# A change to a kernel

A Trainium2 kernel in Tile. Each change is traced through the code before it is run; then its result is given, and at the end why.

## The inputs

From the reference program:

~~~python
D_MODEL = 2048
BATCH = 1
SEQ = 512
DEPTH = 1
N_META = 16
ATTN_WIDTH = D_MODEL // 2
CONV_WIDTH = D_MODEL - ATTN_WIDTH
HEAD_DIM = 128
N_ATTN_HEADS = ATTN_WIDTH // HEAD_DIM
CONV_K = 3
D_FF = -(-(8 * D_MODEL) // (3 * 256)) * 256
Q_BLOCK = 128
IN_COLS = 3 * ATTN_WIDTH + 3 * CONV_WIDTH
EPS = 1e-6
kernel_name = "hymba_stickbreak_shortconv_swiglu"
_drawn_inputs = setup_inputs
def setup_inputs(seed: int = 0) -> dict:
    key = jax.random.key(seed)
    ks = jax.random.split(key, 16)
    f32 = jnp.float32
    def gain(k, shape):
        return 1.0 + 0.02 * jax.random.normal(k, shape, f32)
    return {
        "x": jax.random.normal(ks[0], (BATCH, SEQ, D_MODEL), f32),
        "meta_tokens": jax.random.normal(ks[1], (N_META, D_MODEL), f32),
        "g_mix": gain(ks[2], (DEPTH, D_MODEL)),
        "w_in": jax.random.normal(ks[3], (DEPTH, D_MODEL, IN_COLS), f32) * D_MODEL ** -0.5,
        "g_q": gain(ks[4], (DEPTH, HEAD_DIM)),
        "g_k": gain(ks[5], (DEPTH, HEAD_DIM)),
        "conv_w": jax.random.normal(ks[6], (DEPTH, CONV_K, CONV_WIDTH), f32) * CONV_K ** -0.5,
        "g_attn_out": gain(ks[7], (DEPTH, ATTN_WIDTH)),
        "g_conv_out": gain(ks[8], (DEPTH, CONV_WIDTH)),
        "w_out": jax.random.normal(ks[9], (DEPTH, D_MODEL, D_MODEL), f32) * D_MODEL ** -0.5,
        "g_ffn": gain(ks[10], (DEPTH, D_MODEL)),
        "w_gate": jax.random.normal(ks[11], (DEPTH, D_MODEL, D_FF), f32) * D_MODEL ** -0.5,
        "w_up": jax.random.normal(ks[12], (DEPTH, D_MODEL, D_FF), f32) * D_MODEL ** -0.5,
        "w_down": jax.random.normal(ks[13], (DEPTH, D_FF, D_MODEL), f32) * D_FF ** -0.5,
    }
def setup_inputs(seed=0):
    import zlib
    import numpy as np
    out = dict(_drawn_inputs(seed))
    spreads = {}
    factors = {'g_q': 8.0, 'g_k': 8.0, 'g_attn_out': 5.297, 'g_conv_out': 5.618, 'g_ffn': 5.113}
    for name, (base, spread) in spreads.items():
        noise = np.random.default_rng([zlib.crc32(name.encode()), seed]).standard_normal(out[name].shape)
        drawn = base * np.exp(spread * noise) if base else spread * noise
        out[name] = __import__('jax').numpy.asarray(drawn.astype(out[name].dtype))
    for name, factor in factors.items():
        out[name] = (out[name] * factor).astype(out[name].dtype)
    return out
~~~

## The kernel

This version passes the check below. Parts that the changes do not touch are left out, as marked.

~~~python
import math
from contextlib import ExitStack, nullcontext
import concourse.bass as bass
import concourse.tile as tile
from concourse import mybir
from concourse.masks import make_identity
from concourse._compat import with_exitstack
F32 = mybir.dt.float32
F32R = mybir.dt.float32r
AF = mybir.ActivationFunctionType
ALU = mybir.AluOpType
PSUM = bass.MemoryType.PSUM
P = 128
D = 2048
SEQ = 512
META = 16
L = META + SEQ
HEADS = 8
FF = 5632
KT = D // P
FT = FF // P
CHUNKS = (4, 6, 6, 6)
T2 = SEQ // 2
EPS = 1e-6
Q0 = [0, 112, 240, 368, 496]
@with_exitstack
def hybrid_layer(ctx: ExitStack, tc: tile.TileContext, xT, w_in, w_out, w_gu, w_down, vecs, out):
    nc = tc.nc
    ve, sc, gp, pe = nc.vector, nc.scalar, nc.gpsimd, nc.tensor
    def open_pool(name, bufs=1, **kw):
        return tc.alloc_tile_pool(name=name, bufs=bufs, reuse_waits="tile", **kw)
    keep = ctx.enter_context(tc.tile_pool(name="keep", bufs=1))
# ... lines 33 to 41 left out
    def t512(cols=SEQ, tag="t", bufs=6):
        n_tmp[0] += 1
        return tmp.tile([P, cols], F32, tag=tag, bufs=bufs, name=f"tmp{n_tmp[0]}")
    def small(name):
        return sm.tile([P, 512], F32, tag="sm", name=name)
    vec = keep.tile([P, 75], F32, name="vec")
# ... lines 48 to 53 left out
    ones = const.tile([P, P], F32, name="ones")
    ve.memset(ones, 1.0)
    one = const.tile([P, 1], F32, name="one")
# ... lines 57 to 60 left out
    ident = const.tile([P, P], F32, name="ident")
# ... lines 62 to 67 left out
    carry = const.tile([P, P], F32R, name="carry")
    ve.tensor_copy(carry, later)
    ve.tensor_copy(carry[0:1, :], ones[0:1, :])
    ones_r = keep.tile([P, P], F32R, name="ones_r")
    ve.tensor_copy(ones_r, ones)
    later_r = const.tile([P, P], F32R, name="later_r")
    ve.tensor_copy(later_r, later)
    gq_s = const.tile([P, 1], F32, name="gq_s")
    ve.tensor_scalar(gq_s, g_q, 1.0 / math.sqrt(P), None, ALU.mult)
    acc_h = hpool.tile([P, SEQ], F32, name="acc_h")
    hpool.tile([P, 24], F32, name="pad_h")
    sw_in = sw.tile([P, 6 * 8 * P], F32, name="sw_in")
    sw_split = sw.tile([P, 6 * 8 * P], F32R, name="sw_split")
    def w_place(t, n, i):
        return t[:, i * n * P : (i + 1) * n * P]
    FIRST = ((0, 2), (2, 4), (4, 8), (8, 12), (12, 16))
    CB = 2
    OUT_TILES = [k + 8 * half for k in range(8) for half in (1, 0)]
# ... lines 86 to 94 left out
    CONV = len(pairs)
    def gate_up(f):
        return 8, [w_gu[n, f, k] for k in range(2) for n in range(2)]
    def two_down(j, n):
        return 2 * n, [
            w_down[4 * j + m : 4 * j + m + 3 : 2, k, :, : n * P].rearrange("t p c -> p t c") for k in range(2) for m in range(2)
        ]
    for f in range(FT):
        pairs.append(gate_up(f))
    k0 = CHUNKS[0]
    for j in range(KT // 4):
        pairs.append(two_down(j, k0))
    for n in CHUNKS[1:]:
        for j in range(KT // 2):
            pairs.append((n, [w_down[2 * j + m, k][:, k0 * P : (k0 + n) * P] for k in range(2) for m in range(2)]))
        k0 += n
    QUADS = ("11", "12", "22", "21")
    SIX = CONV + FT + KT // 4
# ... lines 113 to 119 left out
    S_AHEAD = 2
    READ_FIRST = (1, *range(CONV + 9, CONV + 13), *range(CONV + FT, SIX))
    latest, opened, cast, put_off, behind = [None], [None], [None], [], []
    def load_first(i):
        _, a, b = pieces[i]
        at = w_place(sw_in, 8, 4 - i % 3 * 2 + a // 8)
        raws.append(at[:, a % 8 * P : (a % 8 + b - a) * P])
        src = w_in[(8, 0, 16)[i % 3], a // 8][:, a % 8 * P : (a % 8 + b - a) * P]
        tc.keep_in_program_order(nc.sync.dma_start(raws[i], src))
    def quad_place(i, q):
        m = QUADS.index(q)
        return w_place(sw_in, pairs[i][0], m if i < SIX else (4 * (i - SIX) + m) % 6)
    def load_quad(i, q):
        if i < len(pairs):
            n, srcs = pairs[i]
            quads[i, q] = quad_place(i, q)
            src, dst = srcs[("11", "12", "21", "22").index(q)], quads[i, q]
            if len(src.shape) == 3:
                dst = dst.rearrange("p (t c) -> p t c", t=2)
            nc.sync.dma_start(dst, src)
    def load_wide(g, i):
        if i < len(groups_w[g]):
            wide[g, i] = w_place(sw_in, 8, i % 4)
            return nc.sync.dma_start(wide[g, i], groups_w[g][i])
        load_quad((0, CONV)[g], QUADS[i % 4])
    def load_next(i, q):
        m = QUADS.index(q)
        if i == CONV - 1:
            load_wide(1, m)
        elif i < SIX:
            load_quad(i + 1, q)
            if i + 1 == SIX and m == 3:
                load_quad(SIX + 1, QUADS[0])
        else:
            load_quad(i + 1 + (m + 2) // 4, QUADS[(m + 2) % 4])
# ... lines 155 to 162 left out
        def low():
            latest[0] = ve.tensor_tensor(lo, src, hi.bitcast(F32), ALU.subtract)
# ... lines 165 to 168 left out
    def add_quads(i, name, a, b):
        n = pairs[i][0]
        sums[name] = w_place(sw_in, n, (4 if n == 8 else 6) + ((name == "t3") ^ i % 2))
        return ve.tensor_tensor(sums[name], a, b, ALU.add)
    def add_t3(i, b):
        t3 = add_quads(i, "t3", b["12"], b["22"])
        if i == CONV + 1:
            tc.keep_in_program_order(t3)
        load_next(i, "12")
    def add_last(i, b):
        ve.tensor_tensor(sums["t2"], sums["t2"], b["21"], ALU.add)
        load_next(i, "21")
    FIRST_ORDER = (5, 0, 1, 2, 3, 4, 6)
    def read_first(i):
        return tc.issue_after(opened[0].ins) if i in READ_FIRST else nullcontext()
    def prepare():
        kind, i, s = pieces[len(split_w)]
        with tc.high_priority():
            if kind == "first":
                at = len(split_w)
# ... lines 189 to 207 left out
                    def rest():
                        if i - 1 == CONV:
                            add_quads(i, "t1", b["11"], b["12"])
                        low()
                        load_next(i, "11")
# ... lines 213 to 220 left out
            elif s == 1:
                with read_first(i - 1):
                    split_quad(sums["t1"], n)
                    sums["t2"] = sums["t1"]
                    latest[0] = ve.tensor_tensor(sums["t2"], sums["t2"], b["22"], ALU.add)
                    if not swapped:
                        add_t3(i, b)
# ... lines 228 to 236 left out
            elif s == 4:
                split_quad(sums["t3"], n)
            elif s == 5:
                split_quad(b["21"], n)
                if not swapped:
                    add_last(i, b)
            else:
                if swapped:
                    with tc.issue_after(latest[0].ins):
                        add_last(i, b)
                split_quad(sums["t2"], n)
                if i + 1 == SIX:
                    load_quad(SIX + 1, QUADS[1])
    def next_w():
        ahead = max(min(n_first, used[0] + 6), used[0] + 1 + S_AHEAD)
        if used[0] < n_first:
            ahead = min(ahead, n_first + 1)
        while len(split_w) < min(len(pieces), ahead):
            if n_first < len(split_w) <= n_first + S_AHEAD:
                with tc.issue_after(read_q0[3].ins):
                    prepare()
            else:
                prepare()
        used[0] += 1
        return split_w[used[0] - 1]
    waiting = []
    def after(k_tiles, work):
        waiting.append([k_tiles, work])
    def tick():
        for w in waiting:
            w[0] -= 1
        while any(w[0] <= 0 for w in waiting):
            w = next(w for w in waiting if w[0] <= 0)
            waiting.remove(w)
            w[1]()
    def product_steps(parts, acts, n, k=0):
        last = n - 1
        while k <= last:
            hi, lo = next_w()
            ws = [(hi[:, a : a + P], lo[:, a : a + P]) for a in range(0, hi.shape[-1], P)]
            for n_part, (ps, a, b) in enumerate(parts):
                for i, (wh, wl) in enumerate(ws):
                    ah, al = acts[k + i]
                    if ps.shape[-1] > b - a:
                        pe.matmul(two(ps), wh, n_tiles[k + i][:, :, a:b], start=k + i == 0, stop=k + i == last)
                        pe.matmul(ps[:, : b - a], wl, ah[:, a:b], start=False, stop=k + i == last, skip_group_check=True)
                        if (n_part * len(ws) + i + 1) % len(parts) == 0:
                            tick()
                        continue
                    pe.matmul(ps, wh, ah[:, a:b], start=k + i == 0, stop=False)
                    for w, x in ((wl, ah), (wh, al)) if used[0] <= n_first else ((wh, al), (wl, ah)):
                        pe.matmul(ps, w, x[:, a:b], start=False, stop=k + i == last and x is (al if used[0] <= n_first else ah))
                    if (n_part * len(ws) + i + 1) % len(parts) == 0:
                        tick()
            k += len(ws)
            yield
    def product(parts, acts):
        for _ in product_steps(parts, acts, len(acts)):
            pass
    def split(hi, lo, src, eng=ve):
        return sc.copy(hi, src), eng.tensor_tensor(lo, src, hi.bitcast(F32), ALU.subtract)
    def rsqrt(dst, v, n, y=None, t=None, eng=ve, times=None):
        y = t512(n, "r", 3) if y is None else y
        t = t512(n, "r", 3) if t is None else t
        sc.activation(y[:, :n], v, AF.Ln)
        sc.activation(y[:, :n], y[:, :n], AF.Exp, scale=-0.5)
        last = sc.activation(t[:, :n], y[:, :n], AF.Square)
        if times is not None:
            eng.tensor_tensor(y[:, :n], y[:, :n], times, ALU.mult)
        eng.scalar_tensor_tensor(t[:, :n], t[:, :n], -0.5, v, ALU.mult, ALU.mult)
        return last, eng.scalar_tensor_tensor(dst, t[:, :n], 1.5, y[:, :n], ALU.add, ALU.mult)
    def square_sum(acc, src, first, s=None, eng=gp):
        if first:
            sc.activation(acc, src, AF.Square)
        else:
            s = t512(src.shape[-1], "r", 3)[:, : src.shape[-1]] if s is None else s
            sc.activation(s, src, AF.Square)
            eng.tensor_tensor(acc, acc, s, ALU.add)
    dram = ctx.enter_context(tc.tile_pool(name="dram", bufs=1, space=bass.MemoryType.DRAM))
    accp = open_pool("accp")
    xpool = open_pool("xpool", KT, side="right")
    H = L // 2
    n_tiles = [npool.tile([P, 2, L + 48], F32R, name=f"n{k}")[:, :, 40:] for k in range(KT)]
    n_parts = [[t[:, part] for part in range(2)] for t in n_tiles]
    npool.tile([P, 52], F32, name="pad_n")
    n_hl = []
    accs = [rpool.tile([P, L], F32, name=f"acc_x{i}") for i in range(2)]
    acc = accs[0]
    ms, r, eps_r2, r2 = accs[1], rpool.tile([P, L], F32, name="r"), accs[1], acc
    def x_split():
        ve.tensor_tensor(acc, acc, accs[1], ALU.add)
        with tc.high_priority(1 << 20):
            split(hosts[1][:, 2 * SEQ : 2 * SEQ + L], hosts[0][:, :L], acc)
    def x_scale():
        for a in (0, H):
            ps = small(f"ssx{a}")
            for i, t in enumerate((hosts[1][:, 2 * SEQ + a :], hosts[0][:, a:])):
                pe.matmul(ps[:, :H], ones_r, t[:, :H], start=not i, stop=i == 1)
            ve.tensor_scalar(ms[:, a : a + H], ps[:, :H], 1.0 / D, EPS, ALU.mult, ALU.add)
        rsqrt(r, ms, L)
        gp.tensor_scalar(eps_r2, ms, EPS, 0.0, ALU.mult, ALU.add)
        gp.tensor_tensor(r2, r, r, ALU.mult)
    xts = []
    def load_x(k):
        xts.append(xpool.tile([P, L], F32, tag="xt", name=f"xt{k}"))
        nc.sync.dma_start(xts[k], xT[k])
    def split_x(k):
        nh, nl = (t[:, :L] for t in n_parts[k])
        g = g_mix[:, k : k + 1]
        sc.activation(nh, xts[k], AF.Copy, scale=g)
        ve.scalar_tensor_tensor(nl, xts[k], g, nh.bitcast(F32), ALU.mult, ALU.subtract)
        n_hl.append((nh, nl))
    def square_x(k):
        if k < 2:
            sc.activation(accs[k], xts[k], AF.Square)
        else:
            s = t512(L, "r", 3)
            sc.activation(s, xts[k], AF.Square)
            ve.tensor_tensor(accs[k % 2], accs[k % 2], s, ALU.add)
    def flat(ps):
        return ps.rearrange("p a b -> p (a b)")[:, T2 : T2 + L]
    def parts_of_all(ps):
        return [(ps[:, 0, T2:], 0, T2), (ps[:, 1, : L - T2], T2, L)]
    def side_by_side(ps):
        return [(ps[:, 0, :], 0, T2), (ps[:, 1, : L - T2], T2, L)]
    def add_up(ps):
        low = t512(L, "r", 3)[:, :T2]
        sc.copy(low, ps[:, 0, :T2])
        ve.tensor_tensor(ps[:, 0, T2:], ps[:, 0, T2:], low, ALU.add)
    def two(t):
        return t.rearrange("p (a b) -> p a b", a=2)
    def read_qk(ps, g, cols):
        raw = t512(L, "e", 2)[:, :cols]
        s = t512(L, "e2", 2)[:, :cols]
        sc.activation(s, ps, AF.Square)
        last = sc.activation(raw, ps, AF.Copy, scale=g)
        return raw, s, cols, last
    pk0 = pp.tile([P, 2, 512], F32, tag="pp", name="pk0")
    pq0 = small("pq0")
    pv0 = pp.tile([P, 2, 512], F32, tag="pp", name="pv0")
    all_parts = [parts_of_all(pk0), [(pq0, META, L)], parts_of_all(pv0)]
    BY_TILE = 8
    steps = [product_steps(parts, n_hl, KT, BY_TILE) for parts in all_parts]
    def tile_step(a, b):
        while len(split_w) < used[0] + 6:
            prepare()
        ws = split_w[used[0] : used[0] + 3]
        used[0] += 3
        for k in range(a, b):
            kk = slice((k - a) * P, (k - a + 1) * P)
            passes = ((0, 0), (0, 1), (1, 0)) if not k else ((0, 0), (1, 0), (0, 1))
            for ms in ((0,), (1,), (2,)) if not k else ((0, 1, 2),):
                for w, x in passes:
                    for m in ms:
                        for ps, p, q in all_parts[m]:
                            tc.keep_in_program_order(
                                pe.matmul(ps, ws[m][w][:, kk], n_hl[k][x][:, p:q], start=not (k or w or x), stop=False)
                            )
    for a, b in FIRST:
        if not a:
            load_x(0)
        for i in range(3):
            load_first(len(raws))
        for k in range(max(a, 1), b):
            load_x(k)
    for a, b in FIRST:
        for k in range(a, b):
            split_x(k)
        if a < BY_TILE:
            tile_step(a, b)
            continue
        for step in steps:
            next(step)
    read_k0, read_q0 = read_qk(flat(pk0), g_k, L), read_qk(pq0, gq_s, SEQ)
    for k in range(12):
        square_x(k)
    with tc.issue_after(read_k0[3].ins):
        for k in range(12, KT):
            square_x(k)
    after(1, x_split)
    after(2, x_scale)
    xpool.release()
    apool = open_pool("apool", side="right")
    kns = [apool.tile([P, 640], F32, name=f"kn{i}") for i in range(1)]
    v32 = apool.tile([P, 256], F32, name="v32")
    for t in kns:
        gp.memset(t[:, L:640], 0.0)
    gp.memset(v32[:, P:], 0.0)
    apool.tile([P, 1344], F32, tag="sp", name="first_sp")
    accp.tile([P, 48], F32, name="pad_acc")
    acc_c = accp.tile([P, SEQ], F32, name="acc_c")
    acc_a = accp.tile([P, SEQ], F32, name="acc_a")
    N = T2 + 4
    C0 = META - 4
    mpool = open_pool("mpool")
    def host(m, name):
        return mpool.tile([P, 8 * N + (32 if m == 0 else 0)], F32R, tag=f"m{m}", name=name)
    hosts = [host(m, f"host{m}") for m in range(2)]
    lent = {}
    for t, row in zip(hosts, ((("kh", 384), ("kl", 384), ("sh", L), ("sl", L)), (("qh", SEQ), ("ql", SEQ), ("bh", 288), ("bl", 288)))):
        at = 0
        for tag, n in row:
            lent[tag] = t[:, at : at + n]
            at += n
    stpool = open_pool("stpool")
    mix_dram = [dram.tile([P, 4, 4, 2 * N], F32R, name=f"mix_dram{m}") for m in range(2)]
    MIX_AT = (1, 2, 0, 3)
    xpool2 = open_pool("xpool2")
    oa_dram = [dram.tile([P, 2, SEQ], F32R, name=f"oa_dram{h}") for h in range(HEADS)]
    def stage(name):
        return stpool.tile([P, 4 * N], F32R, tag="st_o", bufs=2, name=name)
    xs = {}
    def load_mix(k):
        xs[k] = xpool2.tile([P, 4, N], F32, tag="x", name=f"x_mix{k}")
        for m in range(4):
            at = C0 + m % 2 * T2
            tc.keep_in_program_order(nc.sync.dma_start(xs[k][:, m], xT[k + m // 2 * 8][:, at : at + N]))
    def mix_x(k):
        x = xs[k]
        for i in range(2):
            sc.activation(x[:, 2 * i : 2 * i + 2], x[:, 2 * i : 2 * i + 2], AF.Copy, scale=g_mix[:, k + 8 * i : k + 8 * i + 1])
        a0, a1, b0, b1 = (x[:, m] for m in range(4))
        ve.tensor_tensor(b1, b1, a1, ALU.subtract)
        ve.tensor_tensor(a1, a0, a1, ALU.subtract)
        ve.scalar_tensor_tensor(a0, b1, -1.0, a0, ALU.mult, ALU.subtract)
        ve.scalar_tensor_tensor(b0, a0, -1.0, b0, ALU.mult, ALU.subtract)
        for m in (2, 0):
            st = stage(f"st_x{k}_{m}").rearrange("p (a b n) -> p a b n", a=2, b=2)
            split(st[:, :, 0], st[:, :, 1], x[:, m : m + 2])
            gp.dma_start(mix_dram[k // 4][:, 2 - m : 4 - m, k % 4], st.rearrange("p a b n -> p a (b n)"))
    def qk_norm(read, dst, parts_of, name, at=("sh", "sl")):
        raw, s, cols = read[:3]
        sh, sl = (lent[t][:, :cols] for t in at)
        dst = raw if dst is None else dst
        cuts = [(0, cols)] if cols == SEQ else [(0, T2), (T2, L)]
        split(sh, sl, s)
        def finish():
            v = t512(L, "v", 2)[:, :cols]
            for a, b in cuts:
                q = small(f"ss_{name}{a}")[:, : b - a]
                pe.matmul(q, ones_r, sh[:, a:b], start=True, stop=False)
                pe.matmul(q, ones_r, sl[:, a:b], start=False, stop=True)
                ve.scalar_tensor_tensor(
                    v[:, a:b], q, 1.0 / P, eps_r2[:, L - cols + a : L - cols + b], ALU.mult, ALU.add
                )
            t = stpool.tile([P, 4 * N], F32, tag="st_o", bufs=2, name="t0") if name == "q0" else None
            last, _ = rsqrt(dst, v, cols, times=raw, t=t)
            hi, lo, n = parts_of
            if name == "k0":
                split_k0.append(lambda: split(hi, lo, dst[:, :n]))
                return
            if name != "q0":
                split(hi, lo, dst[:, :n])
                return
            with tc.issue_after(last.ins):
                split_k0.pop()()
            split_q0.extend(split(hi, lo, dst[:, :n]))
            behind.extend([None, split_q0[1]])
        return finish
    split_k0, split_q0 = [], []
    selected = [None]
    SEG = [(0, 512), (512, 912), (912, 1344)]
    def head(h):
        if h:
            pk = pp.tile([P, 2, 512], F32, tag="pp", name=f"pk{h}")
            product(side_by_side(pk), n_hl)
            add_up(pk)
        with tc.issue_after(split_q0[0].ins) if h == 1 else nullcontext():
            read = read_qk(flat(pk), g_k, L) if h else read_k0
        kn = kns[0]
        kh, kl = lent["kh"], lent["kl"]
        after(8 if h else 4, qk_norm(read, kn[:, :L], (kh, kl, 384), f"k{h}"))
        if h:
            load_mix(h - 1)
            pq = pp.tile([P, 2, 512], F32, tag="pp", name=f"pq{h}")
            product([(pq[:, 0, :], META, L)], n_hl)
        read = read_qk(pq[:, 0, :], gq_s, SEQ) if h else read_q0
        qn, qh, ql = read[0], lent["qh"], lent["ql"]
        after(9 if h else 7, qk_norm(read, None, (qh, ql, SEQ), f"q{h}", ("sh", "sl") if h else ("qh", "ql")))
        pv = pv0
        if h:
            pv = pp.tile([P, 2, 512], F32, tag="pp", name=f"pv{h}")
            product(side_by_side(pv), n_hl)
            add_up(pv)
        vts = []
        def scale_v():
            vts.append(t512(L, "e", 2) if h else stpool.tile([P, 4 * N], F32, tag="st_o", bufs=2, name="v0"))
            with tc.high_priority(0 if h else 1 << 20):
                ve.tensor_tensor(vts[0][:, :L], flat(pv), r, ALU.mult)
        if h:
            scale_v()
        else:
            after(2, scale_v)
        if h:
            after(6, lambda: attend(h, kn, kh, kl, qn, qh, ql, turned(h, vts[0])))
        else:
            after(15, lambda: vts.append(turned(h, vts[0])))
            after(21, lambda: attend(h, kn, kh, kl, qn, qh, ql, vts[1]))
    def turned(h, vt):
        ta, tb = small(f"va{h}"), small(f"vb{h}")
        for b in range(4):
            pe.transpose(ta[:, b * P : (b + 1) * P], vt[:, b * P : (b + 1) * P], ident)
        pe.transpose(tb[:16, :P], vt[:, 512:L], ident)
        vh = apool.tile([P, 384], F32R, tag="vh", name=f"vh{h}")
        vl = apool.tile([P, 384], F32R, tag="vl", name=f"vl{h}")
        with nullcontext() if h else tc.issue_after(split_q0[1].ins):
            split(vh, vl, ta[:, :384])
            ve.tensor_copy(v32[:16, P:], tb[:16, :P])
            last = ve.tensor_copy(v32[:, :P], ta[:, 384:512])
        if not h:
            behind[0] = last
        return vh, vl
    def attend(h, kn, kh, kl, qn, qh, ql, v):
        vh, vl = v
        zs = {}
        for b in (2, 1, 0):
            zs[b] = z = small(f"z{h}_{b}")
            kk, q0 = slice(b * P, (b + 1) * P), Q0[b]
            n = SEQ - q0
            if b == 2:
                pe.matmul(z[:, 272:416], kn[:, 384:512], qn[:, 368:], start=True, stop=True)
                pe.matmul(z[:, 416:432], kn[:, 512:640], qn[:, 496:], start=True, stop=True)
            pe.matmul(z[:, :n], kh[:, kk], qh[:, q0:], start=True, stop=False)
            pe.matmul(z[:, :n], kh[:, kk], ql[:, q0:], start=False, stop=False)
            pe.matmul(z[:, :n], kl[:, kk], qh[:, q0:], start=False, stop=True)
        lw = apool.tile([P, 1344], F32, tag="lw", name=f"lw{h}")
        sp = apool.tile([P, 1344], F32, tag="sp", name=f"sp{h}")
        lb = apool.tile([P, 1344], F32, tag="lb", name=f"lb{h}")
        def causal(t, s):
            regions = {0: [(0, 112, 16)], 1: [(0, P, 0)], 2: [(0, P, 0), (272, 400, 0), (416, 432, 0)]}
            for a, b, base in regions[s]:
                v = t[:, SEG[s][0] + a : SEG[s][0] + b]
                selected[0] = gp.affine_select(
                    out=v, in_=v, pattern=[[1, b - a]], compare_op=ALU.is_gt, fill=0.0,
                    base=base, channel_multiplier=-1,
                )
        hl, ws = [None] * 3, [None] * 3
        for s in (2, 1, 0):
            a, b = SEG[s]
            z = zs[s][:, : b - a]
            sc.activation(lw[:, a:b], z, AF.Abs)
            sc.activation(lw[:, a:b], lw[:, a:b], AF.Exp, scale=-1.0)
            sc.activation(lw[:, a:b], lw[:, a:b], AF.Ln, bias=one[:, 0:1])
            ve.scalar_tensor_tensor(sp[:, a:b], z, 0.0, lw[:, a:b], ALU.max, ALU.add)
            ve.scalar_tensor_tensor(lb[:, a:b], z, 0.0, lw[:, a:b], ALU.min, ALU.subtract)
            causal(sp, s)
            th = apool.tile([P, b - a], F32R, tag=f"th{s}", name=f"sph{h}_{s}")
            tl = apool.tile([P, b - a], F32R, tag=f"tl{s}", name=f"spl{h}_{s}")
            split(th, tl, sp[:, a:b])
            hl[s] = (th, tl)
            if s == 2:
                late = lw[:, a : a + 288]
                ve.tensor_copy(late[:, :P], sp[:, 1184:1312])
                ve.tensor_tensor(late[:, P:144], sp[:, 1312:1328], sp[:, 1328:1344], ALU.add)
                gp.memset(late[:, 144:272], 0.0)
                ve.tensor_copy(late[:, 272:], sp[:, 1328:1344])
                bh, bl = lent["bh"], lent["bl"]
                split(bh, bl, late)
            else:
                gp.memset(lw[0:1, a : a + Q0[s + 1] - Q0[s]], 0.0)
        def sums(s):
            a, b = SEG[s]
            th, tl = hl[s]
            c = small(f"c{h}_{s}")
            if s == 2:
                pe.matmul(c[:, :432], later_r, th, start=True, stop=False)
                pe.matmul(c[:, :432], later_r, tl, start=False, stop=False)
                pe.matmul(c[:, P:416], ones_r, bh, start=False, stop=False)
                pe.matmul(c[:, P:416], ones_r, bl, start=False, stop=True)
            else:
                pe.matmul(c[:, : b - a], carry, th, start=True, stop=False)
                pe.matmul(c[:, : b - a], carry, tl, start=False, stop=True)
            if s:
                n, (a0, b0) = SEQ - Q0[s], SEG[s - 1]
                th, tl = hl[s - 1]
                ve.tensor_tensor(lw[0:1, b0 - n : b0], c[0:1, :n], sp[0:1, a : a + n], ALU.add)
                split(th[0:1, :], tl[0:1, :], lw[0:1, a0:b0])
                after(6, lambda: sums(s - 1))
            ve.tensor_tensor(lb[:, a:b], lb[:, a:b], c[:, : b - a], ALU.subtract)
            sc.activation(lw[:, a:b], lb[:, a:b], AF.Exp)
            causal(lw, s)
            n = (512, 400, 272)[s]
            th = apool.tile([P, b - a], F32R, tag=f"th{s}", name=f"wh{h}_{s}")
            tl = apool.tile([P, b - a], F32R, tag=f"tl{s}", name=f"wl{h}_{s}")
            th, tl, w = th[:, :n], tl[:, :n], lw[:, a : a + n]
            ws[s] = (th, tl)
            if s == 2 and not h:
                sc.copy(th, w)
                after(7, lambda: ve.tensor_tensor(tl, w, th.bitcast(F32), ALU.subtract))
            else:
                split(th, tl, w)
            if s == 0:
                after(11, lambda: mix(ws))
        def mix(ws):
            o = small(f"o{h}")
            for b in range(3):
                kk, q0 = slice(b * P, (b + 1) * P), Q0[b]
                th, tl = ws[b]
                pe.matmul(o[:, q0:], vh[:, kk], th, start=b == 0, stop=False)
                pe.matmul(o[:, q0:], vh[:, kk], tl, start=False, stop=False)
                pe.matmul(o[:, q0:], vl[:, kk], th, start=False, stop=False)
            pe.matmul(o[:, Q0[3] :], v32[:, :P], lw[:, 1184:1328], start=False, stop=False)
            pe.matmul(o[:, Q0[4] :], v32[:, P:], lw[:, 1328:1344], start=False, stop=True)
            g = g_att[:, h : h + 1]
            st = stage(f"st_o{h}")[:, : 2 * SEQ].rearrange("p (a b) -> p a b", a=2)
            hi = sc.activation(st[:, 0], o, AF.Copy, scale=g)
            lo = ve.scalar_tensor_tensor(st[:, 1], o, g, st[:, 0].bitcast(F32), ALU.mult, ALU.subtract)
            square_sum(acc_a, o, h == 0, eng=ve)
            gp.dma_start(oa_dram[h], st)
            if h < HEADS - 1:
                with tc.issue_after(hi.ins), tc.issue_after(lo.ins):
                    mix_x(h)
        after(14 if h else 9, lambda: sums(2))
    for h in range(HEADS):
        head(h)
    def token_scale(acc, dst, count, name, work, eng=ve, in_order=False):
        sh, sl = work[:2]
        with tc.high_priority(1 << 20 if in_order else 0):
            split(sh, sl, acc, eng)
        def sums():
            with tc.high_priority(1 << 20 if in_order else 0):
                ps = small(f"ss_{name}")
                first_sum = pe.matmul(ps, ones_r, sh, start=True, stop=False)
                if in_order:
                    tc.keep_in_program_order(first_sum)
                pe.matmul(ps, ones_r, sl, start=False, stop=True)
            def rest(v, y, t):
                ve.tensor_scalar(v, ps, 1.0 / count, EPS, ALU.mult, ALU.add)
                return rsqrt(dst, v, SEQ, y, t, eng)
            return rest
        return sums() if in_order else sums
    def cu_product(name):
        ps = pp.tile([P, 2, 512], F32, tag="pp", name=name)
        product([(ps[:, 0, :T2], C0, C0 + T2), (ps[:, 1, :N], C0 + T2, C0 + T2 + N)], n_hl)
        return ps
    def conv3(y, cu, j):
        sc.activation(y, cu[:, 2 : 2 + SEQ], AF.Copy, scale=cw[:, 3 * j : 3 * j + 1])
        for t in (1, 2):
            ve.scalar_tensor_tensor(y, cu[:, 2 + t : 2 + t + SEQ], cw[:, 3 * j + t : 3 * j + t + 1], y, ALU.mult, ALU.add)
    def gated(p, j, y, gb, s):
        ve.tensor_tensor(p, y, gb, ALU.mult)
        square_sum(acc_c, p, j == 0, s, ve)
        sc.activation(p, p, AF.Copy, scale=g_cnv[:, j : j + 1])
    load_mix(7)
    after(19, lambda: mix_x(7))
    pc = cu_product("pc0")
    cu0 = t512(L, "e", 2)[:, : SEQ + 4]
    ve.tensor_tensor(cu0[:, :T2], pc[:, 0, :T2], r2[:, C0 : C0 + T2], ALU.mult)
    ve.tensor_tensor(cu0[:, T2:], pc[:, 1, :N], r2[:, C0 + T2 :], ALU.mult)
    pu = cu_product("pu0")
    ve.tensor_tensor(cu0[:, :T2], pu[:, 0, :T2], cu0[:, :T2], ALU.mult)
    ve.tensor_tensor(cu0[:, T2:], pu[:, 1, :N], cu0[:, T2:], ALU.mult)
    y0 = t512(L, "e2", 2)[:, :SEQ]
    conv3(y0, cu0, 0)
    pb = small("pb0")
    product([(pb, META, L)], n_hl)
    gb0 = t512(L, "v", 2)[:, :SEQ]
    ve.tensor_tensor(gb0, pb, r[:, META:], ALU.mult)
    assert not waiting
    def mixed_view(t):
        return t[:, : 8 * N].rearrange("p (k a n) -> p k a n", k=4, a=2)
    def load_mixed(t, i, m):
        with tc.high_priority(1 << 20):
            return gp.dma_start(t.rearrange("p k a n -> p k (a n)"), mix_dram[m][:, MIX_AT[i]])
    mixed = [[mixed_view(host(m, f"mixed1_{m}")) for m in range(2)]]
    with tc.issue_after(selected[0].ins):
        for m in range(2):
            load_mixed(mixed[0][m], 0, m)
    apool.release()
    xpool2.release()
    stpool.release()
    ocpool = open_pool("ocpool")
    ocpool.tile([P, 32], F32, name="pad_oc")
    def oc_slot(i, dt, name):
        return ocpool.tile([P, SEQ], dt, tag=f"oc{i}", name=name)
    OC_ORDER = (0, 1, 2, 3, 4, 5, 7, 6)
# ... lines 713 to 717 left out
    mixed += [[mixp.tile([P, 4, 2, N], F32R, name=f"mixed{i}_{m}") for m in range(2)] for i in (2, 3)]
# ... lines 719 to 724 left out
    def raw_block(kh, th, a=0, n=N):
        at = C0 + th * T2 + a
        return lambda part, k: n_parts[k + 8 * kh][part][:, at : at + n]
    def mixed_block(t, a=0, n=N):
        return lambda part, k: t[k // 4][:, k % 4, part, a : a + n]
    def last_block(a=0, n=N):
        return lambda part, k: n_parts[k][part][:, C0 + N + a : C0 + N + a + n]
    def conv_acts(a=0, n=N):
        return [
            raw_block(0, 0, a, n),
            *(mixed_block(t, a, w) for t, w in zip(mixed, (n, n, T2))),
            last_block(a, n),
            raw_block(1, 0, a, T2),
            raw_block(1, 1, a, n),
        ]
    CN = SEQ + 4
    gb1 = oc_slot(7, F32, "gb1")
    pb = pp.tile([P, 2, 512], F32, tag="pp", name="pb1")
# ... lines 743 to 750 left out
    sides_c = ctmp.tile([P, 3, N], F32, name="sides_c")
    def wide_product(parts, acts):
        hi, lo = next_w()
        for ps, a, b in parts:
            for n, (k, ah, al) in enumerate(acts):
                kk = slice(k * P, (k + 1) * P)
                pe.matmul(ps, hi[:, kk], ah[:, a:b], start=n == 0, stop=False)
                pe.matmul(ps, hi[:, kk], al[:, a:b], start=False, stop=False)
                pe.matmul(ps, lo[:, kk], ah[:, a:b], start=False, stop=n == 7)
                if b == SEQ:
                    tick()
    def block_product(ps, act, start):
        hi, lo = next_w()
        i = pieces[used[0] - 1][1]
        m = max(1, ps.shape[-1] // T2)
        cols = ps.shape[-1] // m
        n = pairs[i][0] // m
        for j in range(m):
            p, skip = ps[:, j * cols : (j + 1) * cols], m > 1 or not start
            for k in range(n):
                kk = slice((j * n + k) * P, (j * n + k + 1) * P)
# ... lines 772 to 778 left out
    def go_between():
        if between:
            with tc.high_priority(), tc.issue_after(latest[0].ins):
                between.pop(0)()
    def pair_product(acts, cols, out2, side, fifth=None, hook=None):
        i = pieces[used[0]][1]
        def bank(name):
            return xyz.tile([P, 512], F32, tag=name, name=f"{name}{i}")[:, :cols]
        def read_out(dst, src):
            with tc.high_priority(1 << 20 if i in (CONV, CONV + 1) else 0):
                side_read[0] = sc.copy(dst, src)
        y, z, x = bank("y"), bank("z"), bank("x")
        p1, p5, u2 = side
# ... lines 792 to 814 left out
        while put_off:
            with tc.high_priority(), tc.issue_after(opened[0].ins):
                put_off.pop()()
        if fifth:
            fifth()
        if not first:
            block_product(y[:, :short], acts[5], True)
            return y, lambda dst=None: (block_product(x, acts[6], False), x)[1]
        read_out(u2, x)
        def last(dst=None):
            w = xyz.tile([P, 512], F32, tag="z", name=f"w{i}")[:, :cols]
            block_product(w, acts[6], True)
            dst = u2 if dst is None else dst
            ve.tensor_tensor(dst, w, u2, ALU.add)
            return dst
        return y, last
    def conv_pair(j, fifth=None):
        u = ctmp.tile([P, CN], F32, tag="cu", bufs=2, name=f"cu{j}")
        y, last = pair_product(conv_acts(), N, [u[:, :T2], u[:, T2:]], [sides_c[:, t] for t in range(3)], fifth)
        ve.tensor_tensor(u, u, r2[:, C0:], ALU.mult)
        c = sides_c[:, 0, :T2]
        ve.tensor_tensor(c, y[:, :T2], c, ALU.add)
        ve.tensor_tensor(u[:, :T2], u[:, :T2], c, ALU.mult)
        x = last()
        ve.tensor_tensor(u[:, T2:], x, u[:, T2:], ALU.mult)
        ocf[j] = ctmp.tile([P, SEQ], F32, tag="work0", name="y6") if j == 6 else oc_slot(min(j, 6), F32, f"y{j}")
        conv3(ocf[j], u, j)
    def gate_pair(j):
        b1 = ctmp.tile([P, CN], F32, tag="cu", bufs=2, name=f"b{j}")[:, :SEQ]
        b0 = ctmp.tile([P, CN], F32, name=f"b{j - 1}", tag="b0")[:, :SEQ]
        y, last = pair_product(conv_acts(4, T2), T2, [b1[:, t * T2 : (t + 1) * T2] for t in range(2)], [sides_c[:, t, :T2] for t in range(3)])
        ve.tensor_tensor(b1, b1, r[:, META:], ALU.mult)
        gated(ocf[j], j, ocf[j], b1, b1)
        c = sides_c[:, 0, :T2]
        ve.tensor_tensor(c, y, c, ALU.add)
        ve.tensor_tensor(b0[:, :T2], c, r[:, META : META + T2], ALU.mult)
        x = last()
        ve.tensor_tensor(b0[:, T2:], x, r[:, META + T2 :], ALU.mult)
        gated(ocf[j - 1], j - 1, ocf[j - 1], b0, b0)
    waiting_a = []
    def scale_a():
        w = [ctmp.tile([P, SEQ], F32R, tag=f"work{i}", name=f"acc_{i}") for i in (1, 2)]
        waiting_a.append(token_scale(acc_a, acc_a, 1024, "a", w, ve, True))
    def scale_a_rest():
        waiting_a.pop()(*(ctmp.tile([P, SEQ], F32, tag=f"work{i}", name=f"work_a{i}") for i in range(3)))
# ... lines 860 to 867 left out
    def pad(pool, n):
        pool.tile([P, n // 4], F32, name=f"pad_{pool.name}")
# ... lines 870 to 875 left out
    oa_last = oapool.tile([P, 4, 2, SEQ], F32R, name="oa_last")
# ... lines 877 to 879 left out
    oc_hi = oapool.tile([P, HEADS, SEQ], F32R, name="oc_hi")
# ... lines 881 to 891 left out
    def slots(pool, dt, m, n, name, tail=60, **kw):
        c = 2 * m * n * T2
        t = pool.tile([P, 4 + c + tail], dt, name=name, **kw)
        t = t[:, 4 : 4 + c].rearrange("p (s a k t) -> p s a k t", s=m, a=2, k=n)
        return [t[:, s] for s in range(m)]
    def slot(pool, dt, n, tag, name):
        return slots(pool, dt, 1, n, name, tag=tag)[0]
# ... lines 899 to 902 left out
    fx = {i: dram.tile([P, 2, 8, T2], F32R, name=f"fx{i}") for i in (4, 6)}
    def wide_tmp(tag, dt=F32, bufs=1):
        n_tmp[0] += 1
        return hbuf.tile([P, SEQ], dt, tag=tag, bufs=bufs, name=f"w{n_tmp[0]}")
    def scale_c():
        w = (wide_tmp("st", F32R, 2), wide_tmp("st", F32R, 2), t2, wide_tmp("h", bufs=2), t1)
        sums = token_scale(acc_c, acc_c, 1024, "c", w)
        after(11, lambda: sums()(*w[2:]))
    t1, t2 = (w_place(sw_in, 8, 5)[:, n * SEQ : (n + 1) * SEQ] for n in range(2))
    def load_f(s, n):
        if s == 6:
            for k in range(0, n, 4):
                gp.dma_start(acts[s][:, :, k : k + 4], fx[s][:, :, k : k + 4], max_dma_last_dim=4096)
            return
        for part in range(2):
            gp.dma_start(acts[s][:, part, :n], fx[s][:, part, :n], max_dma_last_dim=4096)
    ps_out = []
    def out_tile():
        i = len(ps_out)
        ps_out.append([[(xyz.tile([P, 512], F32, tag=t, name=f"po{i}{t}"), 0, SEQ)] for t in ("x", "z")])
        if i == KT - 1:
            z, y = ps_out[i][1][0][0], xyz.tile([P, 512], F32, tag="y", name=f"po{i}y")
            ps_out[i][1] = [(y[:, T2:], T2, SEQ), (z[:, :T2], 0, T2)]
    after(3, scale_c)
    for _ in range(2):
        out_tile()
# ... lines 929 to 931 left out
    for i, j in enumerate(OUT_TILES):
# ... lines 933 to 938 left out
        if i == KT - 2:
# ... lines 940 to 944 left out
            sides = fp.tile([P, 3 * T2], F32, name="sides")
# ... lines 946 to 949 left out
            def new_places(i):
                p, m = groups[i]
                for n, t in enumerate(slots(rings_p[p], F32R, m, 6, f"ring{i}", tag=f"ring{i}")):
                    ring[i + n] = t
            def ring_place():
                n_ring[0] += 1
                return ring[(n_ring[0] - 1) % 12]
# ... lines 957 to 960 left out
            acts[4] = slots(fpool_last, F32R, 1, 8, "f4", tail=0)[0]
            with tc.high_priority(1 << 20):
                load_f(4, 7)
        ps = ps_out[i]
        half, k = divmod(j, 8)
        if half == 1:
            src = hbuf.tile([P, 6, T2], F32, tag="src", name=f"src{k}")
        def residual(eng):
            ve.tensor_tensor(t1, ps[0][0][0], acc_a, ALU.mult)
            eng.tensor_tensor(hj, hj, t1, ALU.add)
            for o, a, b in ps[1]:
                ve.tensor_tensor(t2[:, a:b], o, acc_c[:, a:b], ALU.mult)
                eng.tensor_tensor(hj[:, a:b], hj[:, a:b], t2[:, a:b], ALU.add)
                blks = src[:, 2 * half + a // T2 : 2 * half + b // T2]
                sc.activation(blks, hj[:, a:b].rearrange("p (a t) -> p a t", t=T2), AF.Copy, scale=g_ffn[:, j : j + 1])
                if a:
                    late_block()
        def split_f(s, i):
            split(acts[s][:, 0, k], acts[s][:, 1, k], src[:, i])
        def late_block():
            ve.tensor_tensor(src[:, 4], src[:, 3], src[:, 1], ALU.subtract)
            split_f(1, 4)
        def third_block():
            ve.scalar_tensor_tensor(src[:, 4], src[:, 4], -1.0, src[:, 0], ALU.mult, ALU.subtract)
            split_f(2, 4)
        def fourth_block():
            ve.scalar_tensor_tensor(src[:, 5], src[:, 4], -1.0, src[:, 2], ALU.mult, ALU.subtract)
            if i < KT - 1:
                ve.tensor_tensor(src[:, 1], src[:, 0], src[:, 1], ALU.subtract)
            split_f(3, 5)
        def fifth_block():
            ve.tensor_tensor(src[:, 1], src[:, 0], src[:, 1], ALU.subtract)
            split_f(4, 1)
            square_sum(acc_h, hj, False, wide_tmp("h", bufs=2), ve)
            hbuf.release()
            nonlocal apool
            apool = open_pool("apool")
        if i == KT - 1:
            with tc.high_priority(1 << 20):
                residual(ve)
                split_f(0, 0)
            between.extend([third_block, fourth_block, fifth_block])
        else:
# ... lines 1004 to 1014 left out
            if i == KT - 2:
                with tc.high_priority(1 << 20):
                    load_f(6, 8)
        if i < KT - 1:
# ... lines 1019 to 1022 left out
    def ffn_pair(acts, c1, c2, fifth=None, hook=None):
        cols = c1.shape[-1]
        side = [sides[:, n * T2 : n * T2 + cols] if cols == T2 or not n else c2[:, 2 - n] for n in range(3)]
        views = [lambda part, k, t=t: t[:, part, k] for t in acts]
        y, last = pair_product(views, cols, [c2[:, t] for t in range(2)], side, fifth, hook)
        ve.tensor_tensor(c1[:, 0], y, side[0], ALU.add)
        return last(c1[:, 1])
    gu_pool = open_pool("gu_pool", 2)
    def h_scale():
        w = apool.tile([P, 5, SEQ], F32R, tag="s5", name="work_r")
        a, b = apool.tile([P, 2, SEQ], F32, tag="odd", name="work_a"), apool.tile([P, SEQ], F32, tag="even", name="work_b")
        rest = token_scale(acc_h, acc_h, D, "h", (w[:, 0], w[:, 1]), ve, True)
        waiting_h.append(lambda: rest(a[:, 0], a[:, 1], b))
    waiting_h = []
    def h_scale_rest():
        with tc.issue_after(opened[0].ins):
            last, _ = waiting_h.pop()()
        with tc.issue_after(last.ins):
            sc.preload_act_table_set("silu_and_others")
    r_h = two(acc_h)
    fd = [[dram.tile([P, 2, n, T2], F32R, name=f"fd{c}_{s}") for s in range(7)] for c, n in enumerate(CHUNKS)]
    at = [(c, k) for c, n in enumerate(CHUNKS) for k in range(n)]
    def store_acts(blks, n, slots, kp):
        t = apool.tile([P, 2, n, T2], F32R, tag=f"s{n}", name=f"s{kp}_{n}")
        split(t[:, 0], t[:, 1], blks)
        c, k = at[kp]
        for i, s in enumerate(slots):
            if kp < FT // 2 - 1:
                gp.dma_start(fd[c][s][:, :, k], t[:, :, i])
            else:
                nc.sync.dma_start(fd[c][s][:, :, k].bitcast(F32), t[:, :, i].bitcast(F32))
    even = [None]
    open_gates = []
    AT_ONCE = 3 * CHUNKS[0]
    stores = []
    def gate(f, g1, u1, store_later=False):
# ... lines 1059 to 1062 left out
        if f % 2 == 0:
            even[0] = even_f = apool.tile([P, 3, T2], F32, tag="even", name=f"even{f}")
# ... lines 1065 to 1067 left out
        else:
            even_f = even[0]
            odd = apool.tile([P, 5, T2], F32, tag="odd", name=f"odd{f}")
# ... lines 1071 to 1079 left out
    def load_acts(c, s):
        if c < len(CHUNKS):
            n = CHUNKS[c]
            if c:
                rings[c, s] = ring_place()[:, :, :n]
            elif s:
                rings[c, s] = slot(first, F32R, n, f"first{s}", f"first{s}")
            else:
                rings[c, s] = ring[0][:, :, :n]
            for part in range(2):
                gp.dma_start(rings[c, s][:, part], fd[c][s][:, part], max_dma_last_dim=3072)
    for f in range(FT):
        g1 = gu_pool.tile([P, 2, T2], F32, tag="c1", name=f"g{f}")
        u1 = gu_pool.tile([P, 2, T2], F32, tag="c2", name=f"u{f}")
        def store_hook(n):
            if n == 3:
                with tc.issue_after(side_read[0].ins):
                    store_acts(*stores.pop())
        def hook(n):
            if n == max(AT_ONCE - f, 1) and open_gates:
                with tc.issue_after(latest[0].ins):
                    gate(*open_gates.pop(0), True)
            if n == 3 and stores:
                with tc.issue_after(side_read[0].ins):
                    store_acts(*stores.pop())
# ... lines 1105 to 1117 left out
    first = open_pool("ring_first", side="right")
    with tc.high_priority(1 << 20):
        for s in range(1, 7):
            load_acts(0, s)
    d_first = first.tile([P, 4, SEQ], F32, name="d_first")
# ... lines 1123 to 1128 left out
    d = cpool.tile([P, 4, SEQ], F32, name="d")
# ... lines 1130 to 1132 left out
    def add_down(j, c):
        gp.dma_start(two(out[j]), c, accum_op=ALU.add)
    def part(c, n):
        return c[:, :, n * T2 : (n + 1) * T2]
    def down(c1, c2, acts, j, so_far):
        x = ffn_pair(acts, c1, c2)
        ve.tensor_tensor(c2, c2, r_h, ALU.mult)
        if so_far:
            ve.tensor_tensor(c2, c2, so_far[1], ALU.add)
            nc.sync.dma_start(two(out[2 * j + 1]), c2)
        else:
            add_down(2 * j + 1, c2)
        for k, src in enumerate((c1[:, 0], x)):
            ve.tensor_tensor(c1[:, k], src, r_h[:, k], ALU.mult)
            if so_far:
                ve.tensor_tensor(c1[:, k], c1[:, k], so_far[0][:, k], ALU.add)
                nc.sync.dma_start(two(out[2 * j])[:, k], c1[:, k])
        if not so_far:
# ... lines 1151 to 1192 left out
def kernel(**inputs):
# ... lines 1194 to 1196 left out
    def a(name):
        return np.asarray(inputs[name])
    def tiles(w, rows):
        k, n = w.shape
        t = w.reshape(k // rows, rows // P, P, n // P, P).transpose(3, 0, 2, 1, 4)
        return np.ascontiguousarray(t).reshape(n // P, k // rows, P, rows)
    def cols(v):
        return v.reshape(-1, P).T
    xT = np.concatenate([a("meta_tokens"), a("x")[0]], axis=0).T
    down = a("w_down")[0].reshape(FT // 2, 2, P, KT, P).transpose(3, 1, 2, 0, 4)
    arrays = {
# ... lines 1208 to 1212 left out
        "vecs": np.ascontiguousarray(
            np.concatenate(
                [
                    cols(a("g_mix")[0]),
                    cols(a("g_ffn")[0]),
                    cols(a("g_attn_out")[0]),
                    cols(a("g_conv_out")[0]),
                    cols(a("g_q")[0]),
                    cols(a("g_k")[0]),
                    a("conv_w")[0].reshape(3, HEADS, P).transpose(2, 1, 0).reshape(P, 3 * HEADS),
                    np.zeros((P, 1), np.float32),
# ... lines 1224 to 1229 left out
    args = [nc.dram_tensor(n, v.shape, mybir.dt.from_np(v.dtype), kind="ExternalInput").ap() for n, v in arrays.items()]
    out = nc.dram_tensor("out_T", (KT, P, SEQ), F32, kind="ExternalOutput").ap()
# ... lines 1232 to 1237 left out
~~~

## The check

Each version is built for the chip and then run in the instruction-level simulator with its race detector on. The run must end, and the outputs must be finite and agree with the reference within bounds. A version can fail by a data race, a semaphore race, a deadlock, NaN or inf, wrong values, a read of memory that it has not written, or a refusal by the build. The simulator fills memory that was never written with NaN and refuses most reads of bytes that still belong to an earlier tile. Tile gives a tile its slot at its first write; tiles of one tag take their slots in the order in which the code first writes them, while other ready work may be reordered; a deadlock over slots is found when the kernel is built.

## Change 1, to the kernel above

~~~diff
--- before.py
+++ after.py
@@ -414,7 +414,7 @@
         for k in range(12, KT):
             square_x(k)
     after(1, x_split)
-    after(2, x_scale)
+    after(3, x_scale)
     xpool.release()
     apool = open_pool("apool", side="right")
     kns = [apool.tile([P, 640], F32, name=f"kn{i}") for i in range(1)]
@@ -476,11 +476,13 @@
                 q = small(f"ss_{name}{a}")[:, : b - a]
                 pe.matmul(q, ones_r, sh[:, a:b], start=True, stop=False)
                 pe.matmul(q, ones_r, sl[:, a:b], start=False, stop=True)
-                ve.scalar_tensor_tensor(
-                    v[:, a:b], q, 1.0 / P, eps_r2[:, L - cols + a : L - cols + b], ALU.mult, ALU.add
-                )
+                with tc.high_priority(1 << 20 if name in ("k0", "q0") else 0):
+                    ve.scalar_tensor_tensor(
+                        v[:, a:b], q, 1.0 / P, eps_r2[:, L - cols + a : L - cols + b], ALU.mult, ALU.add
+                    )
             t = stpool.tile([P, 4 * N], F32, tag="st_o", bufs=2, name="t0") if name == "q0" else None
-            last, _ = rsqrt(dst, v, cols, times=raw, t=t)
+            with tc.high_priority(1 << 20 if name in ("k0", "q0") else 0):
+                last, _ = rsqrt(dst, v, cols, times=raw, t=t)
             hi, lo, n = parts_of
             if name == "k0":
                 split_k0.append(lambda: split(hi, lo, dst[:, :n]))
@@ -526,7 +528,7 @@
         if h:
             scale_v()
         else:
-            after(2, scale_v)
+            after(3, scale_v)
         if h:
             after(6, lambda: attend(h, kn, kh, kl, qn, qh, ql, turned(h, vts[0])))
         else:
~~~

### Trace

1. The diff, hunk by hunk.
- Hunk 1: `after(2, x_scale)` becomes `after(3, x_scale)`. This touches the trace position of the writes of `ms`, `r`, `eps_r2`, `r2`, two PSUM tiles of tag "sm" and two tiles of tag "r".
- Hunk 2: in `finish` of `qk_norm`, the write of `v` and the `rsqrt` call are wrapped in `tc.high_priority(1 << 20 ...)` for `k0` and `q0`, and offset 0 for other names. Tags "sm", "v", "r", "st_o"; no shape or index changes.
- Hunk 3: `after(2, scale_v)` becomes `after(3, scale_v)` for head 0. This touches `vts[0]` (tag "st_o", bufs=2), `pv0` (tag "pp") and the read of `r`.

2. State of `waiting` before the next tick. No product is traced between `after(1, x_split)` and the end of `head(0)`, since each product there is under `if h`. The list, in insertion order: `x_split` 1, `x_scale` 3, finish `k0` 4, finish `q0` 7, `scale_v` 3, `turned` 15, `attend` 21. The first 16 ticks come from `product(side_by_side(pk), n_hl)` of head 1. `tick` takes `next(w for w in waiting if w[0] <= 0)`, the earliest inserted.

3. The ticks run by hand. `side_by_side` has 2 parts. With 8 tiles per weight piece (the width comes from `prepare`, partly left out), a tick falls when `(n_part * 8 + i + 1) % 2 == 0`.
- Tick 1, after i=1: `x_split`.
- Tick 2, after i=3: nothing now.
- Tick 3, after i=5: `x_scale`, then `scale_v`.
- Tick 4, after i=7: finish `k0`.
- Ticks 7, 15, 21: finish `q0`, `turned`, `attend`.
The order of callbacks is the same as before: both moved entries stood together at tick 2 and stand together at tick 3. Only the `pk1` matmuls of two k-tiles, and possibly no `prepare`, now precede them. `next_w` is called once per piece, before its ticks, so within a piece of 8 no `prepare` falls between ticks 2 and 3.

4. Is `r` written before its first read? `scale_v` runs `ve.tensor_tensor(vts[0][:, :L], flat(pv), r, ALU.mult)`; `r` is written by `rsqrt(r, ms, L)` in `x_scale`. Both reach zero at tick 3 and `x_scale` was inserted first, so the write is traced ahead of the read and Tile draws the edge. Hunk 3 is what keeps this true after hunk 1.

5. Is `eps_r2` ready for finish `k0`? It aliases `accs[1]`: `ms, r, eps_r2, r2 = accs[1], ..., accs[1], acc`. `gp.tensor_scalar(eps_r2, ms, EPS, 0.0, ...)` is traced at tick 3, the read `eps_r2[:, L - cols + a : L - cols + b]` at tick 4 (columns 0:256, 256:528) and tick 7 (16:528). At a count of 5 the read would have seen the sum of squares; 3 < 4 closes it. `r2` is first read after the head loop.

6. Do the `hosts` regions that `x_scale` reads get overwritten by the later trace position? It reads `hosts[1][:, 1024:1552]` (`bh`, `bl` at 1024:1600) and `hosts[0][:, :528]` (`kh` 0:384, `kl` 384:768). `kh`/`kl` are next written by `split_k0.pop()()` at tick 7, and `bh`/`bl` in `attend` at tick 21. The splits into `sh`/`sl` (768:1824) and `qh`/`ql` (0:1024 of host 1) are disjoint from those columns. Tick 3 precedes every overwrite.

7. Slot order per tag. "sm": `pq0`, `ssx0`, `ssx264`, `ss_k00`, `ss_k0256`, `ss_q00`. "st_o": `v0` (tick 3), `t0` (tick 7), two tiles in two slots. "r" (3 slots): the squares of `square_x`, y and t of `x_scale`, y and t of `k0`, then y of `q0`; `low` of `add_up` comes after the whole `pk1` product (16 ticks). The sequences equal those of the passing code. Does a tile wait for a slot whose holder needs it? y of `k0` takes the third slot; t of `k0` needs y or t of `x_scale` released, whose last reader is the write of `r`, which depends on nothing of `k0`. y of `q0` waits likewise on earlier tiles only. No cycle by data.

8. Can the raised priority create a cycle in queue order? The raised VectorE write of `v` needs the "sm" matmuls and `eps_r2` from GpSimd. `eps_r2` overwrites `ms`, so it waits for the reads of `ms` in `rsqrt`: `sc.activation(y, v, AF.Ln)` and `eng.scalar_tensor_tensor(t, t, -0.5, v, ...)`. The whole raised chain is therefore downstream of these, and priority only picks among ready work. The final write of `r` is not upstream by data; the raised `v` write could go ahead of it on VectorE, but it needs no "r" slot, so `r` still follows. Raised ScalarE `Ln` into y of `k0` needs one free slot; the `Square` into t gets its slot only at its first write, after `r` is written on VectorE, which needs nothing further from ScalarE once the `Square` of `x_scale` has run. That `Square` writes an earlier tile of tag "r" than y of `k0`, so first-write order puts it ahead. Closed.

9. `pv0` release. `scale_v` is the reader of `pv0`; delaying it by two k-tiles of matmuls delays that slot. `pk1` need not be waiting on `pv0`: `pk0` is read by `read_qk` beforehand. The next "pp" tile, `pq1`, is traced after tick 16. `scale_v` depends on TensorE only through `ssx0`/`ssx264`, which are traced long before `pq1`. The `bufs` of `pp` and `sm` are left out.

10. `issue_after` edges. `with tc.issue_after(last.ins): split_k0.pop()()` still receives `last`, as the `with` block binds it in the same scope. The edge runs from the ScalarE copy of `kh` to the `Square` of `q0`; that `Square` depends on `ss_q00`, `eps_r2` and its slots, none of which needs `kh`. `t0` needs an "st_o" slot, and one is free beside `v0`. `behind` is consumed in `prepare`, partly left out; its entries are appended at tick 7 as before.

11. Legality and values. `tc.high_priority(1 << 20 if ... else 0)` has the form already used in `read_out` and `token_scale`, with an integer argument. For names other than `k0`, `q0` an offset 0 now wraps these instructions, which at most alters ordering among ready work, with data edges kept by Tile. No operand, engine, dtype or tile is added: the `v` write still has one PSUM input, `q`. PSUM readers of each "sm" tile are unchanged, and live tiles hold separate banks. Space grows by nothing in tile count; arithmetic is identical.

12. Weighing. No fault is certain. The riskiest moved access is the read of `r` in `scale_v`, closed by `after(3, scale_v)` with `x_scale` earlier in `waiting`; next is the read of `eps_r2` at tick 4, closed by `after(3, x_scale)`. The remaining exposure is a slot deadlock at build from the new schedule over "r", "sm" or the weight places, which steps 7 to 10 did not produce from the printed lines. The version is expected to pass.

Verdict before the run: it passes the check (chance of passing: 90 in 100).

### Result

The version passed the check.

## Why change 1 passed

A near version read memory that it had not written, or went out of bounds:

~~~text
RuntimeError: Attempt to read data for sbuf tensor r_147 (id: 36) accessed memory that's uninitialized
~~~

From that version to this one:

~~~diff
--- before.py
+++ after.py
@@ -472,7 +472,4 @@
         split(sh, sl, s)
         def finish():
-            with tc.high_priority(1 << 20 if name in ("k0", "q0") else 0):
-                finish_now()
-        def finish_now():
             v = t512(L, "v", 2)[:, :cols]
             for a, b in cuts:
@@ -480,9 +477,11 @@
                 pe.matmul(q, ones_r, sh[:, a:b], start=True, stop=False)
                 pe.matmul(q, ones_r, sl[:, a:b], start=False, stop=True)
-                ve.scalar_tensor_tensor(
-                    v[:, a:b], q, 1.0 / P, eps_r2[:, L - cols + a : L - cols + b], ALU.mult, ALU.add
-                )
+                with tc.high_priority(1 << 20 if name in ("k0", "q0") else 0):
+                    ve.scalar_tensor_tensor(
+                        v[:, a:b], q, 1.0 / P, eps_r2[:, L - cols + a : L - cols + b], ALU.mult, ALU.add
+                    )
             t = stpool.tile([P, 4 * N], F32, tag="st_o", bufs=2, name="t0") if name == "q0" else None
-            last, _ = rsqrt(dst, v, cols, times=raw, t=t)
+            with tc.high_priority(1 << 20 if name in ("k0", "q0") else 0):
+                last, _ = rsqrt(dst, v, cols, times=raw, t=t)
             hi, lo, n = parts_of
             if name == "k0":
@@ -530,5 +529,5 @@
             scale_v()
         else:
-            after(2, scale_v)
+            after(3, scale_v)
         if h:
             after(6, lambda: attend(h, kn, kh, kl, qn, qh, ql, turned(h, vts[0])))
~~~

The most fragile place is the read of `r` in `scale_v` for head 0: `ve.tensor_tensor(vts[0][:, :L], flat(pv), r, ALU.mult)`. The only writer of `r` is `rsqrt(r, ms, L)` in `x_scale`, which the change delays with `after(3, x_scale)`.

The deciding rule comes from the code. `tick` lowers every count by one and runs the due entries in insertion order, `next(w for w in waiting if w[0] <= 0)`. Tile orders a read behind a write only when the write was traced first. No product is traced between the two `after` calls, so both counts start from the same tick. With `after(3, scale_v)` both fall due at tick 3, `x_scale` was inserted earlier, and the write of `r` precedes the read. In the kernel before the change the same tie held at 2 and 2.

The near version kept `after(2, scale_v)` against `after(3, x_scale)`. The read was traced at tick 2 and the write at tick 3, which matches the message on `r_147`, "accessed memory that's uninitialized". The message names the tensor but not the instruction; `scale_v` is the only printed read of `r` traced before that write, since `gp.tensor_tensor(r2, r, r, ALU.mult)` follows `rsqrt` inside `x_scale` and head 1 reads `r` after its products. On a chip head 0's values would be scaled by stale bytes (not run).

The other early read, `eps_r2` in `finish` of `k0`, comes at tick 4.

The trace in hindsight. The forecast was right. Step 4 decided it: both entries fall due at tick 3, and `x_scale` stands earlier in `waiting`. The near version confirms that `after(3, scale_v)` is the closing line.

Step 8 holds in "the raised `v` write could go ahead of it on VectorE". That write needs `eps_r2`, which overwrites `ms` behind an instruction reading both `ms` and the `Square` result; of the VectorE instructions of `x_scale` it can pass only the final write of `r`, as stated, so the order stands. Step 9 is false in saying that `scale_v` depends on TensorE only through `ssx0`/`ssx264`: it also reads `pv0`, which matmuls write, but those are traced before `head(0)`, so the conclusion stands.

Step 3 assumed 8 tiles per weight piece from `prepare`, left out; steps 9 and 10 rested on unseen `bufs` and `behind` handling. The result settles the slot-deadlock doubt of step 12.

To carry over. When the count of a deferred callback in an `after`/`tick` list is raised, list every tile it writes and check that each deferred reader that needs the values it writes, and whose count starts from the same tick, has a larger count, or an equal count and a later place in the list.
